# A change to a kernel

A Trainium2 kernel in raw Bass. Each change is traced through the code before it is run; then its result is given, and at the end why.

## The inputs

From the reference program:

~~~python
D_MODEL = 1024
BATCH = 1
SEQ = 512
DEPTH = 1
DEC_BATCH = 1
DEC_SEQ = 32
PAST_LEN = 128
CHUNK = 64
N_HEADS = D_MODEL // 128
HEAD_DIM = 64
V_DIM = 2 * HEAD_DIM
QK_WIDTH = N_HEADS * 2 * HEAD_DIM
V_WIDTH = N_HEADS * V_DIM
ROT_DIM = HEAD_DIM // 4
ROPE_THETA = 500000.0
ATTN_SCALE = HEAD_DIM ** -0.5
Q_BLOCK = 128
POOL_WINDOWS = (2, 4, 8, 16)
N_POOL_GROUPS = 4
POOL_WIDTH = D_MODEL // 2
POOL_GROUP_DIM = POOL_WIDTH // N_POOL_GROUPS
POOL_BUF = max(POOL_WINDOWS) - 1
N_EXPERT_GROUPS = 4
EXPERTS_PER_GROUP = 4
N_EXPERTS = N_EXPERT_GROUPS * EXPERTS_PER_GROUP
EXPERT_TOP_K = 2
EXPERT_HIDDEN = D_MODEL // 2
IN_WIDTH = POOL_WIDTH + 2 * QK_WIDTH + V_WIDTH + 2 * D_MODEL
IN_SPLITS = (POOL_WIDTH, POOL_WIDTH + QK_WIDTH, POOL_WIDTH + 2 * QK_WIDTH, POOL_WIDTH + 2 * QK_WIDTH + V_WIDTH)
RMS_EPS = 1e-6
kernel_name = 'hybrid_pool_diffattn_hiermoe_stream_step'
~~~

The reference program's inputs, by name, type and shape:

~~~text
x_prompt: float32 [1, 512, 1024]
x_sample: float32 [1, 32, 1024]
cache_k: float32 [1, 1, 128, 8, 128]
cache_v: float32 [1, 1, 128, 8, 128]
state_pool: float32 [1, 1, 15, 512]
norm_mix_g: float32 [1, 1024]
w_in: float32 [1, 1024, 5632]
b_gate: float32 [1, 2048]
lambda_q1: float32 [1, 64]
lambda_k1: float32 [1, 64]
lambda_q2: float32 [1, 64]
lambda_k2: float32 [1, 64]
subln_g: float32 [1, 128]
pool_w: float32 [1, 4, 128, 128]
pool_scale: float32 [1, 512]
w_pool_branch: float32 [1, 512, 1024]
w_attn_branch: float32 [1, 1024, 1024]
w_out: float32 [1, 1024, 1024]
norm_ffn_g: float32 [1, 1024]
w_router_group: float32 [1, 1024, 4]
b_router_group: float32 [1, 4]
w_router_expert: float32 [1, 4, 1024, 4]
b_router_expert: float32 [1, 4, 4]
w_expert_gate: float32 [1, 16, 1024, 512]
w_expert_up: float32 [1, 16, 1024, 512]
w_expert_down: float32 [1, 16, 512, 1024]
final_norm_g: float32 [1024]
~~~

## The kernel

This version passes the check below. Parts that the changes do not touch are left out, as marked.

~~~python
import math
from contextlib import ExitStack
import concourse.bass as bass
import numpy as np
from concourse import mybir
F32 = mybir.dt.float32
F32R = mybir.dt.float32r
I32 = mybir.dt.int32
ALU = mybir.AluOpType
ACT = mybir.ActivationFunctionType
AX = mybir.AxisListType
P = 128
D = 1024
KD = D // P
SEQ, DEC, PAST = 512, 32, 128
TOK = SEQ + DEC
HALF = TOK // 2
NT = 5
LAST = P - DEC
HEADS, HD, CHUNK = 8, 64, 64
POOLW, NG, GD, BUF = 512, 4, 128, 15
WINDOWS = (2, 4, 8, 16)
EPS = 1e-6
SCALE = HD ** -0.5
LAM_INIT = 0.8 - 0.6 * math.exp(-0.3 * 0)
ROT, THETA = 16, 500000.0
EXPERTS, EG, EPG, HID = 16, 4, 4, 512
Q0, GATE0 = POOLW, POOLW + 3 * D
NEG = -1e30
CLAMP, BIG_SCALE, BIG_SUM = 1.5e18, 2.0 ** -70, 2.0 ** 116
TILES_PER_EXPERT = -(-TOK // P)
# ... lines 32 to 35 left out
SLOT = 1024
RA, S, RM = 4, 4, 24
C_ID, C_COS, C_SIN, C_INV, C_TRI, C_ONE = 0, 128, 288, 448, 508, 636
C_NEGH, C_NEGA, C_IOTA, C_VAL, C_LIST, C_STEP, C_TILE, C_NONE, C_EPS, C_SLOT, C_W = (
    764, 892, 1020, 1036, 1041, 1051, 1055, 1060, 1061, 1062, 1190)
def constants():
    c = np.zeros((P, C_W), np.float32)
    c[:, C_ID:C_ID + P] = np.eye(P)
    pos = np.arange(NT * P).reshape(NT, P)
    pos[4] = np.concatenate([np.arange(SEQ - LAST, SEQ), PAST + np.arange(DEC)])
# ... lines 46 to 70 left out
def build(nc, a, o):
    base0 = nc.sbuf_base
    base0 = (base0 + 63) // 64 * 64
    K = 1024
    ends = [0]
    def at(name, off, shape, dt=F32):
        n = int(np.prod(shape[1:])) * 4
        ends[0] = max(ends[0], off + n)
        return nc.alloc_sbuf_tensor_at(name, shape, dt, offset=base0 + off)
    def region(off):
        pos = [off]
# ... lines 82 to 85 left out
        take.pos = pos
        return take
    with ExitStack() as ctx:
        sem = lambda n: ctx.enter_context(nc.semaphore(n))
        wh = at("wh", 0, [P, S, SLOT], F32R)
        wl = at("wl", 16 * K, [P, S, SLOT], F32R)
# ... lines 92 to 94 left out
        bg = small("bg", [P, 16])
# ... lines 96 to 99 left out
        nlam = small("nlam", [P, 1])
        rsx = small("rsx", [P, NT])
        mx = small("mx", [P, 2, 2])
        nb = small("nb", [P, 2, 2])
        esum = small("esum", [P, 2, 2])
        rinv = small("rinv", [P, 2, 2])
        ssa = small("ssa", [P, NT, HEADS])
        rsa = small("rsa", [P, NT, HEADS])
        ssb = small("ssb", [P, NT, HEADS])
# ... lines 109 to 119 left out
        HR = 60 * K + 384
        hr = region(HR)
        qkv = hr("qkv", [P, NT, 384])
        E = hr("E", [P, 2, 2, 512])
        Am = hr("Am", [P, 512])
# ... lines 125 to 131 left out
        ath = hr("ath", [P, 4, P], F32R)
        atl = hr("atl", [P, 4, P], F32R)
# ... lines 134 to 136 left out
        xn = r0("xn", [P, 2, D])
        r1 = region(HR)
        dd = r1("dd", [P, NG, TOK])
# ... lines 140 to 146 stand in the diff
        rsq = at("rsq", r2.pos[0], [P, D])
        gt = r2("gt", [P, 2, TOK])
        assert r2.pos[0] <= 99 * K
        r3 = region(HR)
# ... lines 151 to 157 stand in the diff
        hl = r3("hl", [P, 4, P], F32R)
        yb = r3("yb", [P, 2, D])
        oht = r3("oht", [P, 2, NT, EXPERTS])
        assert r3.pos[0] <= 99 * K, r3.pos[0]
        att = at("att", 99 * K, [P, NT, HEADS, P])
        r4 = region(100 * K + 512)
        plh = r4("plh", [P, NG, TOK], F32R)
        pll = r4("pll", [P, NG, TOK], F32R)
        hTh = at("hTh", 119 * K, [P, KD, TOK], F32R)
        hTl = at("hTl", 136 * K, [P, KD, TOK], F32R)
# ... lines 168 to 174 stand in the diff
        h2T = r5("h2T", [P, KD, P])
# ... lines 176 to 181 stand in the diff
        lv = r5("lv", [P, ROWS])
        lw = r5("lw", [P, ROWS])
        rt = r5("rt", [P, 16, NT])
        assert r5.pos[0] <= 203 * K, r5.pos[0]
# ... lines 186 to 192 stand in the diff
        gb = at("gb", 203 * K, [P, D])
        rot = at("rot", 203 * K, [P, 4, 160])
        asq = at("asq", 203 * K + 2560, [P, 2, P])
        bsq = at("bsq", 203 * K + 3584, [P, P])
# ... lines 197 to 199 left out
        ps = ctx.enter_context(nc.psum_tensor("ps", [P, 8, 512], F32))
# ... lines 201 to 203 left out
        raw_in = [sem(f"raw_in{i}") for i in range(RA)]
        raw_h = [sem(f"raw_head{i}") for i in range(RA)]
        hi_done, lo_done, mm_done = sem("hi_done"), sem("lo_done"), sem("mm_done")
# ... lines 207 to 210 left out
        last_mm, ws_act, ws_dve, pool_done, dh_done, dl_done = (sem(n) for n in (
            "last_mm", "ws_act", "ws_dve", "pool_done", "pool_hi", "pool_lo"))
        out_done, lam_s, lam_e, lam_done = sem("out_done"), sem("lam_sums"), sem("lam_exp"), sem("lam_done")
        acc_mm, acc_ev, rope_done, vhi_done, vlo_done, ckv_in, kv_out = (sem(n) for n in (
            "acc_mm", "acc_ev", "rope_done", "vhi_done", "vlo_done", "ckv_in", "kv_out"))
        tr_mm, tr_hi, tr_lo, sc_mm, nb_done, exp_done, am_done, ta_mm, ath_done, atl_done, av_mm, av_ev = (
            sem(n) for n in ("tr_mm", "tr_hi", "tr_lo", "sc_mm", "nb_done", "exp_done", "am_done", "ta_mm",
                             "ath_done", "atl_done", "av_mm", "av_ev"))
        an_done, at_mm, at_hi, at_lo = sem("an_done"), sem("at_mm"), sem("at_hi"), sem("at_lo")
        ab_sum, ab_hi, ab_lo, o_mm, o_ev = (sem(n) for n in (
            "ab_sum", "ab_hi", "ab_lo", "o_mm", "o_ev"))
# ... lines 222 to 227 stand in the diff
            "m_hi", "m_lo", "m_mm", "pool_chain", "pool_go", "xg_mm", "xg_hi", "xg_lo"))
        si_done, hid_done, hid_mm, hid_hi, hid_lo, y_ev = (sem(n) for n in (
            "silu_done", "hid_done", "hid_mm", "hid_hi", "hid_lo", "y_ev"))
        g_in = [sem(f"gather_in{i}") for i in range(2)]
        y_out = [sem(f"y_out{i}") for i in range(2)]
        Y0 = (3 * 16, 2 * 16)
        fy_in = [sem(f"fy_in{i}") for i in range(NT)]
        f_out, f_sum, f_rt, f_done = (sem(n) for n in ("f_out", "f_sum", "f_root", "f_done"))
        s_sum, s_rt, s_done, s_ch = (sem(n) for n in ("sample_sum", "sample_root", "sample_done", "sample_chain"))
        s_inv = sem("sample_inverse")
        id_m = cst[:, C_ID:C_ID + P]
        col = lambda t: slice(P * t, P * t + P) if t < 4 else slice(TOK - P, TOK)
        w_in = a["w_in"][0]
        def columns(w, c0, rows0, rows=4):
            return w[rows0 * P:(rows0 + rows) * P, c0:c0 + 256].rearrange("(k p) n -> p k n", p=P)
        ws, jobs = [], []
        def job(stage, i, views):
            jobs.append((stage, i, list(range(len(ws), len(ws) + len(views)))))
            ws.extend(views)
# ... lines 247 to 272 stand in the diff
            m, q = divmod(n - O0, 4)
            return a["w_out"][0][2 * P * q:2 * P * (q + 1), 512 * m:512 * (m + 1)].rearrange("(k p) n -> p k n", p=P)
        def head_source(h, k):
# ... lines 276 to 282 stand in the diff
        new_k, new_v = o["new_k_prompt"][0, 0], o["new_v_prompt"][0, 0]
# ... lines 284 to 292 left out
        def _(sp):
# ... lines 294 to 351 left out
            def head_out(g):
                sp.wait_ge(rope_done, g + 1)
                sp.sem_inc(sp_go, 1)
                for j, (dp, ds) in enumerate(((new_k, new_ks), (new_v, new_vs))):
                    c = slice(P * (j + 1), P * (j + 2))
                    sp.dma_start(dp[:, g, :].rearrange("(t p) c -> p t c", p=P), qkv[:, 0:4, c]).then_inc(kv_out, 16)
                    sp.dma_start(ds[:, g, :], qkv[LAST:P, 4, c]).then_inc(kv_out, 16)
            for q in range(4):
                load_head(H0 + 4 + q, 1, q)
            with sp.Fori(1, HEADS - 1) as h:
                head_loads(h)
# ... lines 363 to 369 stand in the diff
            sp.dma_start(gb[:], a["norm_ffn_g"][0].partition_broadcast(P)).then_inc(gb_in, 16)
# ... lines 371 to 409 left out
            with sp.If(more > 0):
                with sp.Fori(1, TILES_PER_EXPERT) as j:
                    with sp.Fori(0, EXPERTS // 2) as eh:
# ... lines 413 to 415 left out
                        nxt = sp.snap((2 * eh + 2) % EXPERTS)
# ... lines 417 to 499 left out
            nc.gpsimd.tensor_tensor(ob[r, 4, :], ob[r, 4, :], gb[r], ALU.mult).then_inc(s_done, 1)
# ... lines 501 to 507 stand in the diff
                if n >= O0 + S:
                    act.wait_ge(at_mm, NT)
                    if n >= O0 + S + 2:
                        act.wait_ge(mm_done, O0)
                elif n >= S:
                    act.wait_ge(mm_done, n - S + 1)
                w = words(n)
                nc.scalar.activation(split_slot(n)[0][:, 0:w], rawA[:, n % RA, 0:w], ACT.Copy).then_inc(hi_done, 1)
            split = [0]
            def split_to(n):
                while split[0] <= n:
                    hi(split[0])
                    split[0] += 1
            def root(rows, t, scratch, done):
# ... lines 522 to 524 left out
                nc.scalar.activation(rsx[rows, t:t + 1], rsx[rows, t:t + 1], ACT.Sqrt, scale=1.0 / D,
                                     bias=cst[rows, C_EPS:C_EPS + 1]).then_inc(done, 1)
# ... lines 527 to 532 left out
            for t in range(NT):
                act.wait_ge(xt_mm, t + 1)
                b, n0, c0 = 2 * (t % 4), P if t < 4 else DEC, P * t
# ... lines 536 to 546 left out
            for j, (stage, i, chunks) in enumerate(jobs):
# ... lines 548 to 550 left out
                acc = ps[:, b:b + 4, 0:HALF].rearrange("p (c h) n -> p c h n", c=2)
# ... lines 552 to 555 left out
                else:
                    act.wait_ge(mm_done, chunks[-1] + 1)
                if stage == "u":
                    n1 = SEQ - HALF
# ... lines 560 to 569 stand in the diff
                        nc.scalar.activation(ddh[:], dd[:], ACT.Copy).then_inc(dh_done, 1)
                elif stage == "last":
                    nc.scalar.activation(pst[96:P, :, :], ps[96:P, b:b + 2, :], ACT.Copy).then_inc(ws_act, 1)
                elif stage == "pl":
                    for c in range(2):
# ... lines 575 to 587 stand in the diff
                if w == WH:
# ... lines 589 to 591 left out
                act.wait_ge(mm_done, n - S + 1)
                nc.scalar.activation(wh[:, sl, 0:w], rawA[:, sl, 0:w], ACT.Copy).then_inc(hi_done, 1)
            def evacuate(h):
                for t in range(NT):
                    if t < 4:
                        act.wait_ge(acc_mm, 4 * h + t + 1)
                    else:
                        act.wait_ge(mm_done, H0 + 4 * h + 4)
                    if t == 0 and not (isinstance(h, int) and h == 0):
                        act.wait_ge(kv_out, 64 * h)
# ... lines 602 to 608 stand in the diff
                act.wait_ge(ckv_in, 32 * (g + 1))
                nc.scalar.activation(vh[:, 0:NT, :], qkv[:, :, 2 * P:3 * P], ACT.Copy)
                nc.scalar.activation(vh[:, NT, :], ckv[:, 1, :], ACT.Copy).then_inc(vhi_done, 1)
                nxt(3)
                act.wait_ge(tr_mm, 2 * g + 1)
                nc.scalar.activation(qkh[:, :, 0:SEQ], ps[:, 5:7, :], ACT.Copy).then_inc(tr_hi, 1)
                act.wait_ge(tr_mm, 2 * g + 2)
                v = ps[:, 7, 0:2 * P].rearrange("p (m n) -> p m n", m=2)
# ... lines 617 to 669 stand in the diff
                nc.scalar.activation(mh[:, 2 * m:2 * m + 2, :], mA[:, 2 * m:2 * m + 2, :], ACT.Copy).then_inc(ab_hi, 1)
            split_to(NCH - 1)
            for t in range(NT):
# ... lines 673 to 677 left out
                else:
                    act.wait_ge(lo_done, NCH)
# ... lines 680 to 747 left out
        def _(dve):
            V = nc.vector
            links = [0]
            def link(ins, base=0):
                links[0] += 1
                ins.then_inc(dch, 1)
                dve.wait_ge(dch, base + links[0])
# ... lines 755 to 760 left out
            split = [0]
            def split_to(n):
                while split[0] <= n:
                    lo(split[0])
                    split[0] += 1
# ... lines 766 to 768 left out
            def rows_lo(t):
                b, n0, c0 = 2 * (t % 4), P if t < 4 else DEC, P * t
# ... lines 771 to 788 left out
            for i in range(2):
                ins = V.scalar_tensor_tensor(out=lamv[:, 2 * i, :], in0=lamv[:, 2 * i, :], scalar=1.0,
                                             in1=lamv[:, 2 * i + 1, :], op0=ALU.mult, op1=ALU.mult,
                                             accum_out=lame[:, i:i + 1])
# ... lines 793 to 820 left out
            split_to(6)
            for j, (stage, i, chunks) in enumerate(jobs):
                b = 4 * (j % 2)
# ... lines 824 to 830 stand in the diff
                    dve.wait_ge(dh_done, 1)
                    V.tensor_tensor(ddl[:], dd[:], ddh[:].bitcast(F32), ALU.subtract).then_inc(dl_done, 1)
                if stage == "pl":
                    dve.wait_ge(ws_act, count(act_jobs, j))
                    for c in range(2):
                        g = 2 * i + c
                        ins = V.scalar_tensor_tensor(out=pll[:, g, :].rearrange("p (h n) -> p h n", h=2), in0=acc[:, c],
                                                     scalar=psc[:, g:g + 1],
                                                     in1=plh[:, g, :].bitcast(F32).rearrange("p (h n) -> p h n", h=2),
                                                     op0=ALU.mult, op1=ALU.subtract)
                    ins.then_inc(ws_dve, 1)
                if stage == "pA":
# ... lines 843 to 859 stand in the diff
                sin = cst[:, C_SIN:C_SIN + 160].rearrange("p (t g d) -> p t g d", t=NT, g=4)
                tmp = [rot[:, r, :].rearrange("p (t g d) -> p t g d", t=NT, g=4) for r in range(4)]
                dve.wait_ge(acc_ev, NT * (g + 1))
                V.tensor_tensor(tmp[0], x1, cos, ALU.mult)
                V.tensor_tensor(tmp[1], x2, sin, ALU.mult)
                V.tensor_tensor(tmp[2], x2, cos, ALU.mult)
# ... lines 866 to 871 stand in the diff
                nxt(3)
                dve.wait_ge(tr_hi, 3 * g + 1)
                V.tensor_tensor(qkl[:, :, 0:SEQ], ps[:, 5:7, :], qkh[:, :, 0:SEQ].bitcast(F32), ALU.subtract).then_inc(tr_lo, 1)
                dve.wait_ge(tr_hi, 3 * g + 3)
                w = ps[:, 7, 0:2 * P].rearrange("p (m n) -> p m n", m=2)
                V.tensor_tensor(qkl[:, :, SEQ:TOK], w[:, :, LAST:P], qkh[:, :, SEQ:TOK].bitcast(F32),
# ... lines 878 to 930 stand in the diff
            link(V.tensor_tensor(isb[:], isb[:], fin[:], ALU.mult))
            link(V.tensor_scalar(rsa[:], ssa[:], 2.0 ** -40 / P, 2.0 ** -40 * EPS, ALU.mult, ALU.add))
# ... lines 933 to 935 left out
            V.tensor_scalar(fin[:], ssb[:], one, 2.0 ** -20, ALU.is_lt, ALU.mult).then_inc(ms_done, 1)
# ... lines 937 to 939 left out
            for t in range(NT + 1):
# ... lines 941 to 943 left out
                if t:
                    dve.wait_ge(at_hi, t)
                    v, oh, ol = rows_lo(t - 1)
                    V.scalar_tensor_tensor(out=ol, in0=v, scalar=sbg[:, 0:1], in1=oh, op0=ALU.mult,
                                           op1=ALU.subtract).then_inc(at_lo, 1)
            for m in range(4):
                b = 4 * (m % 2)
                acc = ps[:, b:b + 4, 0:HALF].rearrange("p (c h) n -> p c h n", c=2)
# ... lines 952 to 958 stand in the diff
                                mh[:, 2 * m:2 * m + 2, :].bitcast(F32), ALU.subtract).then_inc(ab_lo, 1)
            split_to(NCH - 1)
            dve.wait_ge(gb_in, 32)
            for t in range(NT):
# ... lines 963 to 968 left out
                if t >= 2:
                    dve.wait_ge(y_out[t % 2], 16 * (t // 2))
# ... lines 971 to 976 stand in the diff
                                 rb[:].unsqueeze(1).broadcast_to([P, NT, 20]), ALU.add))
            iota = cst[:, C_IOTA:C_IOTA + EXPERTS].unsqueeze(1).broadcast_to([P, NT, EXPERTS])
# ... lines 979 to 990 left out
            first_max(ra[1][:], EXPERTS, m1, chosen[:, 0], ra[3][:])
            link(V.scalar_tensor_tensor(out=ra[2][:], in0=chosen[:, 0], scalar=2 * NEG, in1=ra[1][:], op0=ALU.mult, op1=ALU.add))
# ... lines 993 to 998 stand in the diff
            row = lambda c, n: cst[:, c:c + n].unsqueeze(1).unsqueeze(1).broadcast_to([P, 2, NT, n])
            values = cst[:, C_LIST:C_LIST + 2 * NT].rearrange("p (k t) -> p k t", k=2)
            link(V.tensor_tensor(oht[:], chosen[:], kt(values, EXPERTS), ALU.mult))
            dve.wait_ge(pos_mm, 1)
            pos = ps[:, 7, 0:NT * EXPERTS].rearrange("p (t e) -> p t e", t=NT).unsqueeze(1).broadcast_to([P, 2, NT, EXPERTS])
# ... lines 1004 to 1090 left out
        def _(pe):
            T = nc.tensor
            def three(out, sh, sl, mh_, ml_, start, stop, **kw):
                T.matmul(out, sh, mh_, start=start, stop=False, **kw)
                T.matmul(out, sh, ml_, start=False, stop=False, **kw)
                return T.matmul(out, sl, mh_, start=False, stop=stop, **kw)
# ... lines 1097 to 1112 left out
            def stationary(chunk_ids, banks, rhs_h, rhs_l, k_first, k_last):
                k = k_first
                for n in chunk_ids:
# ... lines 1116 to 1125 left out
                    ins.then_inc(mm_done, 1)
                return ins
            for j, (stage, i, chunks) in enumerate(jobs):
                b = 4 * (j % 2)
                if j >= 2:
# ... lines 1131 to 1137 stand in the diff
                elif stage == "last":
                    for k, c1 in enumerate((BUF + SEQ, UW)):
# ... lines 1140 to 1142 left out
                else:
                    pe.wait_ge(lo_done, chunks[0] + 1)
# ... lines 1145 to 1154 left out
            def project(h, j):
                n = H0 + 4 * h + j // 2
                sl, k = (H0 + j // 2) % S, j % 2
                if k == 0:
                    pe.wait_ge(lo_done, n + 1)
                wc = slice(384 * k, 384 * k + 384)
                for t in range(NT):
                    if j == 0:
                        if isinstance(h, int) and h == 0:
                            if t == 0:
                                pe.wait_ge(ws_act, len(act_jobs))
                                pe.wait_ge(ws_dve, len(dve_jobs))
                        else:
                            pe.wait_ge(acc_ev, NT * (h - 1) + t + 1)
                    ins = three(ps[:, t, 0:384], hTh[:, j, col(t)], hTl[:, j, col(t)], wh[:, sl, wc], wl[:, sl, wc],
                                j == 0, j == KD - 1)
                    if j == KD - 1 and t < 4:
                        ins.then_inc(acc_mm, 1)
                if k == 1:
                    ins.then_inc(mm_done, 1)
# ... lines 1175 to 1215 left out
            def values(g, t):
# ... lines 1217 to 1221 left out
                ins.then_inc(av_mm, 1)
            def attend_step(g, s):
                if s >= 2:
                    values(g, s - 2)
                if s < NT:
                    scores(g, s)
                if 1 <= s <= NT:
                    turn_probs(g, s - 1)
# ... lines 1230 to 1253 stand in the diff
                    pe.wait_ge(av_ev, NT * HEADS)
# ... lines 1255 to 1294 left out
            for t in (NT - 2, NT - 1):
                turn_rows(t)
# ... lines 1297 to 1307 stand in the diff
                    ins = T.matmul(ps[:, 4, 0:ROWS], slot_hot[:, k, t, :],
                                   item_hot[:, k, t].rearrange("p j e -> p (j e)"), start=(k == t == 0), stop=(k == 1 and t == NT - 1))
# ... lines 1310 to 1392 left out
~~~

## The check

Each version is built for the chip and then run in the instruction-level simulator with its race detector on. The run must end, and the outputs must be finite and agree with the reference within bounds. A version can fail by a data race, a semaphore race, a deadlock, NaN or inf, wrong values, a read of memory that it has not written, or a refusal by the build. The simulator fills memory that was never written with NaN and refuses most reads of bytes that still belong to an earlier tile.

## Change 1, to the kernel above

~~~diff
--- before.py
+++ after.py
@@ -140,7 +140,6 @@
         ddh = r1("ddh", [P, NG, TOK], F32R)
         ddl = r1("ddl", [P, NG, TOK], F32R)
         B1 = r1("B1", [P, NG, UW])
-        sg = r1("sg", [P, 2, TOK])
         r2 = region(HR)
         mh = r2("mh", [P, KD, TOK], F32R)
         ml = r2("ml", [P, KD, TOK], F32R)
@@ -151,7 +150,7 @@
         xg = r3("xg", [P, 2, D])
         xh = r3("xh", [P, KD, P], F32R)
         xl = r3("xl", [P, KD, P], F32R)
-        slot_hot = at("slot_hot", r3.pos[0], [P, 2, NT, P])
+        slot_hot = at("slot_hot", r3.pos[0], [P, 2, NT, P], F32R)
         hid = r3("hid", [P, HID])
         hsl = r3("hsl", [P, HID])
         hh = r3("hh", [P, 4, P], F32R)
@@ -168,7 +167,7 @@
         mA = at("mA", 153 * K, [P, KD, TOK])
         U = at("U", 153 * K, [P, NG, UW])
         B2 = at("B2", 162 * K, [P, NG - 1, UW])
-        gB = at("gB", 170 * K, [P, KD, TOK])
+        gate = at("gate", 170 * K, [P, KD, TOK])
         rawA = at("rawA", 187 * K, [P, RA, SLOT])
         rawM = at("rawM", 99 * K, [P, RM, SLOT])
         r5 = region(195 * K)
@@ -176,6 +175,7 @@
         lg = r5("lg", [P, NT, EG + EXPERTS])
         ra = [r5(f"ra{i}", [P, NT, EXPERTS]) for i in range(4)]
         chosen = r5("chosen", [P, 2, NT, EXPERTS])
+        cum = r5("cum", [P, NT + 1, EXPERTS])
         pk = r5("pk", [P, 2, NT])
         pj = r5("pj", [P, 2, NT])
         ge = r5("ge", [P, 2, NT, TILES_PER_EXPERT])
@@ -186,7 +186,7 @@
         woh = [at(f"woh{i}", o * K, [P, 2, SLOT], F32R) for i, o in enumerate((99, 119))]
         wol = [at(f"wol{i}", o * K, [P, 2, SLOT], F32R) for i, o in enumerate((107, 127))]
         hb = at("hb", 187 * K, [P, 2, D])
-        item_hot = at("item_hot", 195 * K, [P, 2, NT, TILES_PER_EXPERT, EXPERTS])
+        item_hot = at("item_hot", 195 * K, [P, 2, NT, TILES_PER_EXPERT, EXPERTS], F32R)
         fy = at("fy", 99 * K, [P, NT, 2, D])
         ob = at("ob", 139 * K, [P, NT, D])
         fsq = at("fsq", 159 * K, [P, 2, D])
@@ -222,6 +222,7 @@
         gb_in, h2_done, h2_mm, h2_ev, lg_mm, gd_done, ge_done, sel_done, pos_mm, hot_done, ls_mm, id_done, xg_clear = (
             sem(n) for n in ("gain_in", "h2_done", "h2_mm", "h2_ev", "lg_mm", "gd_done", "ge_done",
                              "sel_done", "pos_mm", "hot_done", "list_mm", "id_done", "xg_clear"))
+        cum_done, gb_mm, gb_ev, gate_done = sem("cum_done"), sem("gate_mm"), sem("gate_ev"), sem("gate_done")
         sp_go = sem("sp_go")
         m_raw = [sem(f"m_raw{i}") for i in range(RM)]
         m_hi, m_lo, m_mm, p_ch, p_go, xg_mm, xg_hi, xg_lo = (sem(n) for n in (
@@ -247,26 +248,30 @@
         for i in range(2):
             job("u", i, [columns(w_in, 256 * i, 4 * q) for q in range(2)])
         for i in range(4):
-            job("gB", i, [columns(w_in, GATE0 + D + 256 * i, 4 * q) for q in range(2)])
+            job("gA", i, [columns(w_in, GATE0 + 256 * i, 4 * q) for q in range(2)])
         jobs.append(("last", 0, []))
         job("pl", 0, [a["pool_w"][0].rearrange("g c e -> c g e")])
         jobs.append(("pl", 1, [len(ws) - 1]))
         for i in range(4):
-            job("gA", i, [columns(w_in, GATE0 + 256 * i, 4 * q) for q in range(2)])
             job("pA", i, [columns(a["w_pool_branch"][0], 256 * i, 0)])
         H0 = len(ws)
-        AB0 = H0 + 4 * HEADS
+        GB0 = H0 + 4 * HEADS
+        AB0 = GB0 + 8
         O0 = AB0 + 8
         NCH = O0 + 8
         act_jobs = [j for j, (s, _, _) in enumerate(jobs) if s != "pA"]
         dve_jobs = [j for j, (s, _, _) in enumerate(jobs) if s in ("pl", "pA")]
         count = lambda js, j: sum(1 for v in js if v <= j)
         WH = 768
+        GATE_BLOCKS = {0: (2,), 2: (3,), 3: (4,), 4: (5,)}
         def words(n):
             if n < H0:
                 return 512 if n == jobs[7][2][0] else SLOT
-            return WH if n < AB0 else SLOT
+            return WH if n < GB0 else SLOT
         def later_source(n):
+            if n < AB0:
+                m, q = divmod(n - GB0, 2)
+                return columns(w_in, GATE0 + D + 256 * m, 4 * q)
             if n < O0:
                 m, q = divmod(n - AB0, 2)
                 return columns(a["w_attn_branch"][0], 256 * m, 4 * q)
@@ -276,7 +281,7 @@
             return w_in[P * k:P * (k + 1), Q0:Q0 + 3 * D].rearrange(
                 "p (s h c) -> p s h c", s=3, h=HEADS)[:, :, h, :]
         def arrival(n):
-            return raw_in[n % RA], 16 * sum(1 for m in range(n + 1) if m % RA == n % RA and not H0 <= m < AB0)
+            return raw_in[n % RA], 16 * sum(1 for m in range(n + 1) if m % RA == n % RA and not H0 <= m < GB0)
         def raw_view(n, src):
             d = rawA[:, n % RA, 0:words(n)]
             return d.rearrange("p (k n) -> p k n", k=src.shape[1])
@@ -363,7 +368,7 @@
             head_loads(HEADS - 1)
             head_out(HEADS - 1)
             sp.wait_ge(ws_act, len(act_jobs))
-            for n in range(AB0 + 4, O0):
+            for n in range(GB0 + 4, O0):
                 src = later_source(n)
                 load(n, src)
             sp.wait_ge(an_done, 1)
@@ -501,7 +506,7 @@
         @block.scalar
         def _(act):
             def hi(n, w=None):
-                if H0 <= n < AB0:
+                if H0 <= n < GB0:
                     act.wait_ge(raw_h[n % RA], 32 * ((n - H0) // 4 + 1))
                 else:
                     act.wait_ge(*arrival(n))
@@ -560,10 +565,10 @@
                     nc.scalar.activation(U[:, 2 * i:2 * i + 2, BUF:BUF + HALF], acc[:, :, 0, :], ACT.Copy)
                     nc.scalar.activation(U[:, 2 * i:2 * i + 2, BUF + HALF:BUF + SEQ], acc[:, :, 1, 0:n1], ACT.Copy)
                     nc.scalar.activation(U[:, 2 * i:2 * i + 2, US:UW], acc[:, :, 1, n1:HALF], ACT.Copy).then_inc(ws_act, 1)
-                elif stage == "gB":
+                elif stage == "gA":
                     for c in range(2):
-                        ins = nc.scalar.activation(gB[:, 2 * i + c, :].rearrange("p (h n) -> p h n", h=2), acc[:, c],
-                                                   ACT.Sigmoid, bias=bg[:, KD + 2 * i + c:KD + 2 * i + c + 1])
+                        ins = nc.scalar.activation(gate[:, 2 * i + c, :].rearrange("p (h n) -> p h n", h=2), acc[:, c],
+                                                   ACT.Sigmoid, bias=bg[:, 2 * i + c:2 * i + c + 1])
                     ins.then_inc(ws_act, 1)
                     if i == 2:
                         act.wait_ge(pool_done, 1)
@@ -575,13 +580,6 @@
                         g = 2 * i + c
                         ins = nc.scalar.activation(plh[:, g, :].rearrange("p (h n) -> p h n", h=2), acc[:, c],
                                                    ACT.Copy, scale=psc[:, g:g + 1])
-                    ins.then_inc(ws_act, 1)
-                elif stage == "gA":
-                    if i:
-                        act.wait_ge(ws_dve, 2 + i)
-                    for c in range(2):
-                        ins = nc.scalar.activation(sg[:, c, :].rearrange("p (h n) -> p h n", h=2), acc[:, c],
-                                                   ACT.Sigmoid, bias=bg[:, 2 * i + c:2 * i + c + 1])
                     ins.then_inc(ws_act, 1)
             def hi_head(q, n, rnd, w=WH):
                 sl = (H0 + q) % S
@@ -602,7 +600,30 @@
                         act.wait_ge(tr_lo, 3 * h)
                         act.wait_ge(vlo_done, h)
                     nc.scalar.activation(qkv[:, t, :], ps[:, t, 0:384], ACT.Copy).then_inc(acc_ev, 1)
-            def attend(g, nxt):
+            def step(g, s):
+                if s >= 2:
+                    act.wait_ge(av_mm, NT * g + s - 1)
+                    nc.scalar.activation(bsq[:], ps[:, 7, 0:P], ACT.Square, scale=BIG_SCALE,
+                                         accum_out=ssb[:, s - 2, bass.ds(g, 1)])
+                    nc.scalar.activation(att[:, s - 2, g, :], ps[:, 7, 0:P], ACT.Copy).then_inc(av_ev, 1)
+                if 1 <= s <= NT:
+                    kb = s if s < NT else 2
+                    act.wait_ge(ta_mm, NT * g + s)
+                    nc.scalar.activation(ath[:, 0:kb, :], ps[:, 7, 0:kb * P].rearrange("p (k n) -> p k n", k=kb),
+                                         ACT.Copy).then_inc(ath_done, 1)
+                if s < NT:
+                    n = P * (s + 1) if s < 4 else 2 * P
+                    act.wait_ge(nb_done, NT * g + s + 1)
+                    if s >= 2:
+                        act.wait_ge(am_done, NT * g + s - 1)
+                    elif not (isinstance(g, int) and g == 0):
+                        act.wait_ge(am_done, NT * g)
+                    for m in range(2):
+                        ins = nc.scalar.activation(E[:, s % 2, m, 0:n], ps[:, 5 + m, 0:n], ACT.Exp,
+                                                   bias=nb[:, s % 2, m:m + 1], scale=SCALE,
+                                                   accum_out=esum[:, s % 2, m:m + 1])
+                    ins.then_inc(exp_done, 1)
+            def attend(g, nxt, gate_blocks={}):
                 act.wait_ge(acc_ev, NT * (g + 1))
                 if not (isinstance(g, int) and g == 0):
                     act.wait_ge(av_mm, NT * g)
@@ -617,53 +638,59 @@
                 nc.scalar.activation(qkh[:, :, SEQ:TOK], v[:, :, LAST:P], ACT.Copy).then_inc(tr_hi, 1)
                 nc.scalar.activation(ckh[:], ps[:, 7, 2 * P:3 * P], ACT.Copy).then_inc(tr_hi, 1)
                 nxt(4)
-                for s in range(NT + 2):
-                    if s >= 2:
-                        act.wait_ge(av_mm, NT * g + s - 1)
-                        nc.scalar.activation(bsq[:], ps[:, 7, 0:P], ACT.Square, scale=BIG_SCALE,
-                                             accum_out=ssb[:, s - 2, bass.ds(g, 1)])
-                        nc.scalar.activation(att[:, s - 2, g, :], ps[:, 7, 0:P], ACT.Copy).then_inc(av_ev, 1)
-                    if 1 <= s <= NT:
-                        kb = s if s < NT else 2
-                        act.wait_ge(ta_mm, NT * g + s)
-                        nc.scalar.activation(ath[:, 0:kb, :], ps[:, 7, 0:kb * P].rearrange("p (k n) -> p k n", k=kb),
-                                             ACT.Copy).then_inc(ath_done, 1)
-                    if s < NT:
-                        n = P * (s + 1) if s < 4 else 2 * P
-                        act.wait_ge(nb_done, NT * g + s + 1)
-                        if s >= 2:
-                            act.wait_ge(am_done, NT * g + s - 1)
-                        elif not (isinstance(g, int) and g == 0):
-                            act.wait_ge(am_done, NT * g)
-                        for m in range(2):
-                            ins = nc.scalar.activation(E[:, s % 2, m, 0:n], ps[:, 5 + m, 0:n], ACT.Exp,
-                                                       bias=nb[:, s % 2, m:m + 1], scale=SCALE,
-                                                       accum_out=esum[:, s % 2, m:m + 1])
-                        ins.then_inc(exp_done, 1)
+                for s in range(NT):
+                    for b in gate_blocks.get(s, ()):
+                        gate_block(b)
+                    step(g, s)
                     if s == 2:
                         nxt(5)
                     if s == 4:
                         nxt(6)
+            def gate_block(b):
+                if b % 2:
+                    act.wait_ge(mm_done, GB0 + b + 1)
+                else:
+                    act.wait_ge(gb_mm, b // 2 + 1)
+                nc.scalar.activation(gate[:, b, :].rearrange("p (h n) -> p h n", h=2),
+                                     ps[:, 2 * (b % 2):2 * (b % 2) + 2, 0:HALF], ACT.Copy).then_inc(gb_ev, 1)
             split_to(H0 + 6)
             act.wait_ge(out_done, 32)
             evacuate(0)
             def head(h, w_next=WH):
                 n = H0 + 4 * h
+                if not (isinstance(h, int) and h == 1):
+                    step(h - 2, NT)
+                    step(h - 2, NT + 1)
                 attend(h - 1, lambda k: hi_head(k % 4, n + k, h + k // 4, WH if k == 3 else w_next))
                 evacuate(h)
-            with act.Fori(1, HEADS - 1) as h:
+            head(1)
+            with act.Fori(2, HEADS - 1) as h:
                 head(h)
             head(HEADS - 1, SLOT)
-            split[0] = AB0 + 3
-            attend(HEADS - 1, lambda k: split_to(AB0 + 3))
+            act.wait_ge(ws_dve, len(dve_jobs))
+            split[0] = GB0 + 3
+            gate_block(0)
+            step(HEADS - 2, NT)
+            gate_block(1)
+            step(HEADS - 2, NT + 1)
+            attend(HEADS - 1, lambda k: split_to({3: GB0 + 3, 4: GB0 + 5, 5: GB0 + 7, 6: AB0 + 1}[k]), GATE_BLOCKS)
+            gate_block(6)
+            step(HEADS - 1, NT)
+            step(HEADS - 1, NT + 1)
             act.wait_ge(ms_done, 1)
             nc.scalar.activation(rsa[:], rsa[:], ACT.Sqrt).then_inc(rt_done, 1)
+            gate_block(7)
             for t in range(NT):
                 act.wait_ge(at_mm, t + 1)
                 b, n0, c0 = 2 * (t % 4), P if t < 4 else DEC, P * t
                 v = ps[:, b:b + 2, :].rearrange("p b (k n) -> p b k n", k=4)[:, :, :, P - n0:P]
                 nc.scalar.activation(hTh[:, :, c0:c0 + n0].rearrange("p (b k) n -> p b k n", b=2), v,
                                      ACT.Copy, scale=sbg[:, 0:1]).then_inc(at_hi, 1)
+            split_to(AB0 + 3)
+            for c in range(KD):
+                if c == 0:
+                    act.wait_ge(gb_ev, KD)
+                nc.scalar.activation(gate[:, c, :], gate[:, c, :], ACT.Sigmoid, bias=bg[:, KD + c:KD + c + 1]).then_inc(gate_done, 1)
             for m in range(4):
                 split_to(AB0 + 2 * m + 4)
                 act.wait_ge(ab_sum, m + 1)
@@ -824,7 +851,7 @@
                 acc = ps[:, b:b + 4, 0:HALF].rearrange("p (c h) n -> p c h n", c=2)
                 if chunks:
                     split_to(min(chunks[-1] + 3, H0 + 2))
-                if stage == "gB" and i < 4:
+                if stage == "gA":
                     for _ in range(4):
                         next(steps, None)
                 if stage == "last":
@@ -843,17 +870,45 @@
                     dve.wait_ge(ws_act, count(act_jobs, j))
                     dve.wait_ge(mm_done, chunks[-1] + 1)
                     V.tensor_tensor(mA[:, 2 * i:2 * i + 2, :].rearrange("p c (h n) -> p c h n", h=2), acc,
-                                    sg[:].rearrange("p c (h n) -> p c h n", h=2), ALU.mult).then_inc(ws_dve, 1)
+                                    gate[:, 2 * i:2 * i + 2, :].rearrange("p c (h n) -> p c h n", h=2),
+                                    ALU.mult).then_inc(ws_dve, 1)
             def lo_head(q, n, w=WH):
                 sl = (H0 + q) % S
                 dve.wait_ge(hi_done, n + 1)
                 V.tensor_tensor(wl[:, sl, 0:w], rawA[:, sl, 0:w], wh[:, sl, 0:w].bitcast(F32),
                                 ALU.subtract).then_inc(lo_done, 1)
             per_head = 1 + 5 * NT
-            def attend(g, base, nxt):
-                def lk(ins):
-                    link(ins, base)
-                links[0] = 0
+            per_tail = 6
+            def step(g, s, lk):
+                if 1 <= s <= NT:
+                    t = s - 1
+                    n = P * (t + 1) if t < 4 else 2 * P
+                    dve.wait_ge(exp_done, NT * g + s)
+                    lk(V.reciprocal(rinv[:, t % 2, :], esum[:, t % 2, :]))
+                    V.tensor_tensor(rinv[:, t % 2, 1:2], rinv[:, t % 2, 1:2], nlam[:], ALU.mult)
+                    lk(V.tensor_scalar(E[:, t % 2, 0, 0:n], E[:, t % 2, 0, 0:n], rinv[:, t % 2, 0:1], None, ALU.mult))
+                    if t:
+                        dve.wait_ge(ta_mm, NT * g + t)
+                    V.scalar_tensor_tensor(out=Am[:, 0:n], in0=E[:, t % 2, 1, 0:n], scalar=rinv[:, t % 2, 1:2],
+                                           in1=E[:, t % 2, 0, 0:n], op0=ALU.mult, op1=ALU.add).then_inc(am_done, 1)
+                if s < NT:
+                    n = P * (s + 1) if s < 4 else 2 * P
+                    dve.wait_ge(sc_mm, NT * g + s + 1)
+                    lk(V.tensor_reduce(mx[:, s % 2, :], ps[:, 5:7, 0:n], AX.X, ALU.max))
+                    V.tensor_scalar(nb[:, s % 2, :], mx[:, s % 2, :], -SCALE, None, ALU.mult).then_inc(nb_done, 1)
+                if 1 <= s <= NT:
+                    kb = s if s < NT else 2
+                    dve.wait_ge(ath_done, NT * g + s)
+                    V.tensor_tensor(atl[:, 0:kb, :], ps[:, 7, 0:kb * P].rearrange("p (k n) -> p k n", k=kb),
+                                    ath[:, 0:kb, :].bitcast(F32), ALU.subtract).then_inc(atl_done, 1)
+                if s >= 2:
+                    dve.wait_ge(av_ev, NT * g + s - 1)
+                    lk(V.tensor_scalar(asq[:, 0, :], att[:, s - 2, g, :], CLAMP, -CLAMP, ALU.min, ALU.max))
+                    ins = V.scalar_tensor_tensor(out=asq[:, 1, :], in0=asq[:, 0, :], scalar=1.0,
+                                                 in1=asq[:, 0, :], op0=ALU.mult, op1=ALU.mult,
+                                                 accum_out=ssa[:, s - 2, bass.ds(g, 1)])
+                    lk(ins)
+            def rope(g, lk):
                 v = qkv[:, :, 0:256].rearrange("p t (g d) -> p t g d", g=4)
                 x1, x2 = v[:, :, :, 0:8], v[:, :, :, 8:16]
                 cos = cst[:, C_COS:C_COS + 160].rearrange("p (t g d) -> p t g d", t=NT, g=4)
@@ -866,6 +921,7 @@
                 lk(V.tensor_tensor(tmp[3], x1, sin, ALU.mult))
                 V.tensor_tensor(x1, tmp[0], tmp[1], ALU.subtract)
                 V.tensor_tensor(x2, tmp[2], tmp[3], ALU.add).then_inc(rope_done, 1)
+            def attend(g, nxt, lk):
                 dve.wait_ge(vhi_done, g + 1)
                 V.tensor_tensor(vl[:, 0:NT, :], qkv[:, :, 2 * P:3 * P], vh[:, 0:NT, :].bitcast(F32), ALU.subtract)
                 V.tensor_tensor(vl[:, NT, :], ckv[:, 1, :], vh[:, NT, :].bitcast(F32), ALU.subtract).then_inc(vlo_done, 1)
@@ -878,53 +934,41 @@
                                 ALU.subtract).then_inc(tr_lo, 1)
                 V.tensor_tensor(ckl[:], ps[:, 7, 2 * P:3 * P], ckh[:].bitcast(F32), ALU.subtract).then_inc(tr_lo, 1)
                 nxt(4)
-                for s in range(NT + 2):
-                    if 1 <= s <= NT:
-                        t = s - 1
-                        n = P * (t + 1) if t < 4 else 2 * P
-                        dve.wait_ge(exp_done, NT * g + s)
-                        lk(V.reciprocal(rinv[:, t % 2, :], esum[:, t % 2, :]))
-                        V.tensor_tensor(rinv[:, t % 2, 1:2], rinv[:, t % 2, 1:2], nlam[:], ALU.mult)
-                        lk(V.tensor_scalar(E[:, t % 2, 0, 0:n], E[:, t % 2, 0, 0:n], rinv[:, t % 2, 0:1], None, ALU.mult))
-                        if t:
-                            dve.wait_ge(ta_mm, NT * g + t)
-                        V.scalar_tensor_tensor(out=Am[:, 0:n], in0=E[:, t % 2, 1, 0:n], scalar=rinv[:, t % 2, 1:2],
-                                               in1=E[:, t % 2, 0, 0:n], op0=ALU.mult, op1=ALU.add).then_inc(am_done, 1)
-                    if s < NT:
-                        n = P * (s + 1) if s < 4 else 2 * P
-                        dve.wait_ge(sc_mm, NT * g + s + 1)
-                        lk(V.tensor_reduce(mx[:, s % 2, :], ps[:, 5:7, 0:n], AX.X, ALU.max))
-                        V.tensor_scalar(nb[:, s % 2, :], mx[:, s % 2, :], -SCALE, None, ALU.mult).then_inc(nb_done, 1)
-                    if 1 <= s <= NT:
-                        kb = s if s < NT else 2
-                        dve.wait_ge(ath_done, NT * g + s)
-                        V.tensor_tensor(atl[:, 0:kb, :], ps[:, 7, 0:kb * P].rearrange("p (k n) -> p k n", k=kb),
-                                        ath[:, 0:kb, :].bitcast(F32), ALU.subtract).then_inc(atl_done, 1)
-                    if s >= 2:
-                        dve.wait_ge(av_ev, NT * g + s - 1)
-                        lk(V.tensor_scalar(asq[:, 0, :], att[:, s - 2, g, :], CLAMP, -CLAMP, ALU.min, ALU.max))
-                        ins = V.scalar_tensor_tensor(out=asq[:, 1, :], in0=asq[:, 0, :], scalar=1.0,
-                                                     in1=asq[:, 0, :], op0=ALU.mult, op1=ALU.mult,
-                                                     accum_out=ssa[:, s - 2, bass.ds(g, 1)])
-                        lk(ins)
+                for s in range(NT):
+                    step(g, s, lk)
                     if s == 2:
                         nxt(5)
                     if s == 4:
                         nxt(6)
-                assert links[0] == per_head
             dve.wait_ge(lam_done, 1)
             dve.wait_ge(out_done, 32)
             split_to(H0 + 6)
-            d0 = links[0]
+            d1 = links[0] + per_head - per_tail
             def head(h, w_next=WH):
                 n = H0 + 4 * h
-                attend(h - 1, d0 + per_head * (h - 1), lambda k: lo_head(k % 4, n + k, WH if k == 3 else w_next))
-            with dve.Fori(1, HEADS - 1) as h:
+                first = isinstance(h, int) and h == 1
+                base = 0 if first else d1 + per_head * (h - 2)
+                if not first:
+                    links[0] = 0
+                lk = lambda ins: link(ins, base)
+                rope(h - 1, lk)
+                if not first:
+                    step(h - 2, NT, lk)
+                    step(h - 2, NT + 1, lk)
+                attend(h - 1, lambda k: lo_head(k % 4, n + k, WH if k == 3 else w_next), lk)
+                assert links[0] == (d1 if first else per_head)
+            head(1)
+            with dve.Fori(2, HEADS - 1) as h:
                 head(h)
             head(HEADS - 1, SLOT)
-            split[0] = AB0 + 3
-            attend(HEADS - 1, d0 + per_head * (HEADS - 1), lambda k: split_to(AB0 + 3))
-            links[0] = d0 + per_head * HEADS
+            links[0] = d1 + per_head * (HEADS - 2)
+            split[0] = GB0 + 3
+            rope(HEADS - 1, link)
+            step(HEADS - 2, NT, link)
+            step(HEADS - 2, NT + 1, link)
+            attend(HEADS - 1, lambda k: split_to({3: GB0 + 3, 4: GB0 + 5, 5: GB0 + 7, 6: AB0 + 1}[k]), link)
+            step(HEADS - 1, NT, link)
+            step(HEADS - 1, NT + 1, link)
             big, one = BIG_SUM / (BIG_SCALE ** -2), 2.0 ** 128 * BIG_SCALE ** 2
             link(V.tensor_scalar(fin[:], ssb[:], big, None, ALU.is_ge))
             link(V.tensor_scalar(isb[:], ssb[:], one, 2.0 ** -40 * BIG_SCALE ** -2 / P, ALU.min, ALU.mult))
@@ -952,7 +996,8 @@
                 four = lambda r: r.rearrange("p c (h n) -> p c h n", h=2)
                 split_to(AB0 + 2 * m + 4)
                 dve.wait_ge(mm_done, AB0 + 2 * m + 2)
-                link(V.tensor_tensor(four(gt[:]), acc, four(gB[:, 2 * m:2 * m + 2, :]), ALU.mult))
+                dve.wait_ge(gate_done, 2 * m + 2)
+                link(V.tensor_tensor(four(gt[:]), acc, four(gate[:, 2 * m:2 * m + 2, :]), ALU.mult))
                 V.tensor_tensor(mA[:, 2 * m:2 * m + 2, :], mA[:, 2 * m:2 * m + 2, :], gt[:], ALU.add).then_inc(ab_sum, 1)
                 dve.wait_ge(ab_hi, m + 1)
                 V.tensor_tensor(ml[:, 2 * m:2 * m + 2, :], mA[:, 2 * m:2 * m + 2, :],
@@ -971,6 +1016,7 @@
                     dve.wait_ge(h2_mm, t - 1)
                 V.scalar_tensor_tensor(out=hb[:, t % 2, :], in0=x[:, t, :], scalar=rsx[:, t:t + 1], in1=gb[:],
                                        op0=ALU.mult, op1=ALU.mult).then_inc(h2_done, 1)
+            V.memset(cum[:, 0, :], 0.0)
             dve.wait_ge(lg_mm, NT)
             bc = lambda r, n: r.unsqueeze(2).broadcast_to([P, NT, n])
             link(V.tensor_tensor(lg[:], ps[:, 6, 0:NT * 20].rearrange("p (t n) -> p t n", t=NT),
@@ -993,6 +1039,12 @@
             first_max(ra[2][:], EXPERTS, m2, chosen[:, 1], ra[3][:])
             link(V.tensor_tensor(ra[1][:], chosen[:, 0], chosen[:, 1], ALU.add))
             V.tensor_tensor(ra[1][:], ra[1][:], bc(cst[:, C_VAL:C_VAL + NT], EXPERTS), ALU.mult).then_inc(sel_done, 1)
+            link(V.tensor_copy(cum[:, 1, :], ra[1][:, 0, :]))
+            for t in range(1, NT):
+                ins = V.tensor_tensor(cum[:, t + 1, :], cum[:, t, :], ra[1][:, t, :], ALU.add)
+                if t < NT - 1:
+                    link(ins)
+            ins.then_inc(cum_done, 1)
             V.tensor_tensor(rt[:, 8:12, :].rearrange("p g t -> p t g"), gl, bc(gmax, EG), ALU.subtract)
             V.tensor_tensor(rt[:, 12, :], m2, m1, ALU.subtract).then_inc(gd_done, 1)
             kt = lambda r, n: r.unsqueeze(3).broadcast_to([P, 2, NT, n])
@@ -1131,7 +1183,7 @@
                     pe.wait_ge(ws_act, count(act_jobs, j - 2))
                     if count(dve_jobs, j - 2):
                         pe.wait_ge(ws_dve, count(dve_jobs, j - 2))
-                if stage in ("u", "gB", "gA"):
+                if stage in ("u", "gA"):
                     stationary(chunks, b, hTh, hTl, 0, KD - 1)
                 elif stage == "pA":
                     stationary(chunks, b, plh, pll, 0, NG - 1)
@@ -1230,24 +1282,55 @@
             for j in range(KD):
                 project(0, j)
             def head(h):
-                project(h, 0)
-                project(h, 1)
+                for j in range(2):
+                    project(h, j)
+                    if not (isinstance(h, int) and h == 1):
+                        attend_step(h - 2, NT + j)
                 turn(h - 1)
                 project(h, 2)
-                for s in range(NT + 2):
+                for s in range(NT):
                     attend_step(h - 1, s)
-                    if s + 3 < KD:
-                        project(h, s + 3)
-            with pe.Fori(1, HEADS - 1) as h:
+                    project(h, s + 3)
+            head(1)
+            with pe.Fori(2, HEADS - 1) as h:
                 head(h)
             head(HEADS - 1)
+            def gate_block(b):
+                if b < 2:
+                    pe.wait_ge(acc_ev, NT * (HEADS - 1) + 2 * b + 2)
+                else:
+                    pe.wait_ge(gb_ev, b - 1)
+                for k in range(KD):
+                    n = GB0 + 2 * (b // 2) + k // 4
+                    if k % 4 == 0:
+                        pe.wait_ge(lo_done, n + 1)
+                    c0 = 256 * (k % 4) + P * (b % 2)
+                    for h in range(2):
+                        tc = slice(HALF * h, HALF * (h + 1))
+                        ins = three(ps[:, 2 * (b % 2) + h, 0:HALF], wh[:, n % S, c0:c0 + P], wl[:, n % S, c0:c0 + P],
+                                    hTh[:, k, tc], hTl[:, k, tc], k == 0, k == KD - 1)
+                    if b % 2 and k == 3:
+                        ins.then_inc(mm_done, 1)
+                ins.then_inc(mm_done if b % 2 else gb_mm, 1)
+            gate_block(0)
+            attend_step(HEADS - 2, NT)
+            gate_block(1)
+            attend_step(HEADS - 2, NT + 1)
             turn(HEADS - 1)
-            for s in range(NT + 2):
+            for s in range(NT):
+                for b in GATE_BLOCKS.get(s, ()):
+                    gate_block(b)
                 attend_step(HEADS - 1, s)
+            gate_block(6)
+            attend_step(HEADS - 1, NT)
+            attend_step(HEADS - 1, NT + 1)
+            gate_block(7)
             for t in range(NT):
                 pe.wait_ge(an_done, t + 1)
                 if t == 0:
                     pe.wait_ge(acc_ev, NT * HEADS)
+                if t < 2:
+                    pe.wait_ge(gb_ev, KD - 1 + t)
                 if t == 2:
                     pe.wait_ge(exp_done, NT * HEADS)
                 if t == 3:
@@ -1297,11 +1380,13 @@
                 logits(t)
             pe.wait_ge(sel_done, 1)
             ones, tri = cst[:, C_ONE:C_ONE + P], cst[:, C_TRI:C_TRI + P]
-            for t in range(NT + 1):
-                for j in range(min(t + 1, NT)):
-                    ins = T.matmul(ps[:, 7, 16 * t:16 * t + 16], tri if j == t else ones, ra[1][:, j, :],
-                                   start=(j == 0), stop=(j == min(t, NT - 1)))
-            ins.then_inc(pos_mm, 1)
+            T.matmul(ps[:, 7, 0:NT * EXPERTS], tri, ra[1][:].rearrange("p t e -> p (t e)"), start=True, stop=False,
+                     skip_group_check=True)
+            pe.wait_ge(cum_done, 1)
+            T.matmul(ps[:, 7, 0:NT * EXPERTS], ones, cum[:, 0:NT, :].rearrange("p t e -> p (t e)"), start=False, stop=True,
+                     skip_group_check=True)
+            T.matmul(ps[:, 7, NT * EXPERTS:(NT + 1) * EXPERTS], ones, cum[:, NT, :], start=True, stop=True,
+                     skip_group_check=True).then_inc(pos_mm, 1)
             for k in range(2):
                 pe.wait_ge(hot_done, k + 1)
                 for t in range(NT):
~~~

### Trace

1. Hunks in order.
- SBUF: `sg` is dropped. `slot_hot` and `item_hot` become F32R, `gB` becomes `gate`, and `cum` `[P, 6, 16]` joins `r5`.
- New semaphores: `cum_done`, `gb_mm`, `gb_ev`, `gate_done`.
- Jobs: the gA jobs move to the front. The gB weights become chunks `GB0..GB0+7`, so `AB0 = GB0+8`. `words`, `later_source`, `arrival`, `hi` and the SP loop follow.
- ScalarE: gA writes `gate`. `step` is split out, with steps NT and NT+1 delayed into the next head. `gate_block` copies banks 0-1 or 2-3, and late sigmoids run in place.
- VectorE: pA reads `gate`. `step`, `rope` and `attend` are split and the link bases change. There is a `gate_done` wait, a memset of `cum`, a prefix sum and `cum_done`.
- TensorE: tails are delayed, gate blocks added, and the position matmuls in bank 7 become three.

2. Does `r5` fit? The limit is 8192 bytes from 195 K. Raw sizes are `h2T` 4096, `lg` 400, `ra` 1280, `chosen` 640, `cum` 384, `pk` 40, `pj` 40, `ge` 200, `lv` 320, `lw` 320 and `rt` 320, with `ROWS` taken as 5*16. The sum is 8040. If the omitted `take` rounds to 64 bytes, `lg` becomes 448, `pk` and `pj` 64 each, and `ge` 256, giving 8192 exactly. `assert r5.pos[0] <= 203 * K` admits equality.

3. `gate` is 8*544*4 = 17408 bytes, from 170 K to 187 K, where `rawA` begins. Block 0 overwrites what pA read. `act.wait_ge(ws_dve, len(dve_jobs))` stands ahead of `gate_block(0)`, and every pA increments `ws_dve`. That reuse is ordered.

4. Link counts. `rope` makes 1. Steps 0 to 4 make 1, 3, 5, 5, 5, which is 19. Steps 5 and 6 make 4 and 2. So `per_tail` = 6, a full head is 26 = 1+5*5, and the first is 20. `d1 = links[0] + 20`; head 1 runs with base 0 and ends at d1. Head 2 has base d1, head 4 has d1+52, head 7 has d1+130. The value after it, d1+156, equals `d1 + per_head * (HEADS - 2)`. No wait is off.

5. Delayed tails, head h=2: TensorE runs `project(2,0)`, whose `acc_ev` waits are 6..10, given by `evacuate(1)`. Then comes `attend_step(0,5)`. ScalarE runs `step(0,5)` straight after `evacuate(1)`; VectorE runs `rope(1)` (waits `acc_ev` 10), then `step(0,5)`. `turn(1)` follows both tails. h=5 repeats this with the indices shifted. For the last head the gate copies interleave identically: block 0, step 5, block 1, step 6. No cycle is visible; the bodies of `turn`, `scores` and `values` are left out.

6. Gate chunks. Block 1 increments `mm_done` at k=3 (count GB0+1) and at k=7 (GB0+2). ScalarE waits `GB0 + b + 1` = GB0+2 for b=1, and `gb_mm` >= 1 for b=0. Splitting GB0+4 needs `mm_done` >= GB0+1, issued before `turn(7)`. Chunk GB0+6 needs GB0+3, from block 3 at s=2; ScalarE reaches `nxt(5)` after that step. AB0 and AB0+1 need GB0+5 and GB0+6, from block 5 at s=4, before `nxt(6)`. AB0+2 and AB0+3 come after block 7. All arrive.

7. Banks: block 0 takes banks 0-1 after `acc_ev` 37, block 1 takes banks 2-3 after 39, and later blocks wait `gb_ev` >= b-1, the copy of block b-2. The printed attention work in `step` uses 5-7. The attention turning waits `gb_ev` 7 for banks 0-1 and 8 for banks 2-3. ScalarE overwrites `hTh` only after `gate_block(7)` has waited for the final matmul reading it.

8. In-place sigmoids read what ScalarE itself copied. Here `act.wait_ge(gb_ev, KD)` requires all eight copies complete. VectorE waits `gate_done` 2m+2, which is 2 for m=0 and 8 for m=3.

9. Position arithmetic: `cum[t]` is the sum of tiles before t, so tri times `ra[1]` plus ones times `cum[0:5]` reproduces the old sums, and `cum[5]` gives the total. The second matmul adds on 80 columns. The third clears bits of bank 7 but not the data, as the Trainium skill's PSUM page says of `first_mm`; its columns 80-95 are disjoint. Values are right if the inputs are. For F32R, the writers of `slot_hot` and `item_hot` are left out.

10. `V.memset(cum[:, 0, :], 0.0)` lands inside old `rawA` bytes. `split_to(NCH - 1)` has already passed on VectorE, and each printed `lo_head` pattern waits `hi_done`; `lo` itself is left out.

11. Who orders `ra[1]` into the prefix sum? The adjacent lines are `V.tensor_tensor(ra[1][:], ra[1][:], bc(...), ALU.mult).then_inc(sel_done, 1)` and then `link(V.tensor_copy(cum[:, 1, :], ra[1][:, 0, :]))`. The first is not linked. `link` increments and waits after its own instruction, so the wait for the copy lies behind the copy. The wait ahead, from linking the `chosen` addition, covers that addition but not the multiply. VectorE has no wait on `sel_done` between the two; the hunk is contiguous.

12. Does one queue close it? The Trainium skill's VectorE page says the DRAIN does not make a same-engine read after write safe and names a semaphore as one thing that removes the stale read; without one, the tail of the preceding write was seen stale. Before the change the instructions after `sel_done` read `gl`, `gmax`, `m1` and `m2`, not `ra[1]`, so no wait was required. Printed dependent pairs are otherwise fenced: `mx` to `nb`, `gt` to `mA`, `asq` halves. The copy reads columns 0-15 of an 80-column write, with nothing ordering it.

13. Later adds read `ra[1][:, t]` after the linked copy completed, hence after the multiply in the FIFO, so only the copy is exposed. The chain `cum[1]` to `cum[5]` is linked at t=1, 2, 3; the last add carries `cum_done`, awaited by TensorE.

14. Ranking: the head restructuring and gate blocks hold on the printed lines. The unordered write and read of `ra[1]` exists on every schedule, so the race detector is expected to report it before any value is compared. Wrong routing counts would only be a consequence. The forecast is a data race on `ra[1]`.

Verdict before the run: it fails with a data race (chance of passing: 13 in 100).

### Result

The version failed with a data race.

~~~text
RaceCondition: Single-core race (core 0)
READ(plh_110) without proper synchronization with prior op WRITE(plh_110) which is Activation instruction #52, but this READ is only synchronized with Activation instructions through #51.
Prior Instruction I-1277 : ACT Activation wait:S[mm_done]>=13 out=[dt.float32r@plh_110_set+1088:[[2176, 128], [1, 544]]] in=[dt.float32@ps_set:[[4096, 128], [512, 2], [1, 272]], 0, dt.float32@psc_54_set+2:[[4, 128], [1, 1]], 0] func=ActivationFunctionType.Copy 
Current Instruction I-4405 :  PE Matmult out=[dt.float32@ps_set+2048:[[4096, 128], [1, 272]]] in=[dt.float32r@plh_110_set+1088:[[2176, 128], [1, 272]], dt.float32r@wh_49_set+1536:[[4096, 128], [1, 128]]] start_tensor_calc=False stop_tensor_calc=False tile_size=(128, 128) tile_position=(0, 0) 
~~~

## Trying a fix

The message sets a tensor-engine read of `plh` at offset 1088 against Activation #52, ordered only through #51. With `TOK` 544, 1088 is group 2, which the `pl` job with i=1 writes. Its `mm_done` wait of 13 is 4 `u` chunks, 8 gate chunks and the pool chunk. Jobs now run u 0-1, gA 2-5, last 6, pl 7-8, pA 9-12. Job 9 has b=4, the message's `ps` offset 2048, and waits only on counts through job 7. Deleting the gA job ahead of each pA set this off: the first pA used to be job 10, whose j-2 was pl 1. The repair must wait for job 8 on `ws_act`, and on `ws_dve` for `pll`, just before pA's matmuls. The unordered `ra[1]` copy of step 11 needs a wait as well.

~~~diff
--- before.py
+++ after.py
@@ -1040,4 +1040,5 @@
             link(V.tensor_tensor(ra[1][:], chosen[:, 0], chosen[:, 1], ALU.add))
             V.tensor_tensor(ra[1][:], ra[1][:], bc(cst[:, C_VAL:C_VAL + NT], EXPERTS), ALU.mult).then_inc(sel_done, 1)
+            dve.wait_ge(sel_done, 1)
             link(V.tensor_copy(cum[:, 1, :], ra[1][:, 0, :]))
             for t in range(1, NT):
@@ -1187,4 +1188,7 @@
                     stationary(chunks, b, hTh, hTl, 0, KD - 1)
                 elif stage == "pA":
+                    if i == 0:
+                        pe.wait_ge(ws_act, count(act_jobs, j - 1))
+                        pe.wait_ge(ws_dve, count(dve_jobs, j - 1))
                     stationary(chunks, b, plh, pll, 0, NG - 1)
                 elif stage == "last":
~~~

For pA 0 the counts are 9 on `ws_act` and 2 on `ws_dve`, so both halves of pl 1 have finished. Neither increment needs a pA matmul on the printed lines, so no cycle should arise. The `sel_done` wait orders the multiply before the copy without changing a link count. The remaining risk is a later fault hidden by this early stop, in the delayed tails, gate chunks or F32R routing tiles, whose neighbours are partly left out. Chance of passing: 66 in 100.

The patched version passed the check.

The pass confirms that the patched version runs clean in the simulator; it was not run on a chip. The `plh` and `pll` waits cure the fault and keep the moved jobs; they give up only an overlap of the first pA matmuls with the second pl's evacuation. That overlap was unsafe for the matmuls that read groups 2 and 3; groups 0 and 1 come from the first pl, which the old waits cover. The `ws_act` line repeats what `ws_dve` 2 implies, since VectorE's pl waits on `ws_act` first. The `sel_done` hunk was not tested alone.

## Why change 1 failed

The deciding rule comes from the code and the message: a read needs a wait or an explicit drain that covers its writer, and the wait for `count(act_jobs, j - 2)` guards the reuse of the banks and covers data written through job j-2, not the data of job j-1. Before the change the gA job between the second pl and the first pA supplied the missing distance. The same rule holds inside VectorE for `ra[1]`, where no run isolated the gap. On a chip TensorE could read old `plh` bytes, since the Trainium skill's page "Trainium Architecture — The Big Picture" says engines synchronize only through semaphores: harm.

The trace in hindsight. The outcome was reached by a wrong cause: no step traced the moved jobs against the j-2 waits, which step 1 did not set beside the new order. Step 14 does not hold in "The forecast is a data race on `ra[1]`": the reported race is on `plh`, ScalarE write against TensorE read. Steps 11 and 12 name a second fault that the message does not show. The patched version adds `dve.wait_ge(sel_done, 1)` before the copy; that the copy races alone is not run. Recounted and holding: links 20 and 26, d1+156, `mm_done` GB0+2, `acc_ev` 37 and 39. The patched version, which keeps the head split and gate blocks, supports steps 4 to 8. Steps 2, 5, 9 and 10 leaned on left-out lines.

To carry over. When jobs are reordered in a pipeline whose consumer waits only for job j-2, recompute for each job that reads an earlier job's output whether its producer is now j-1. A removed neighbour may have supplied the missing distance.
